# A change to a kernel

A Trainium2 kernel in Tile. Each change is traced through the code before it is run; then its result is given, and at the end why.

## The inputs

From the reference program:

~~~python
D_MODEL = 1024
BATCH = 1
SEQ = 256
DEPTH = 1
CONV_CH = D_MODEL // 2
CONV_WIDTH = 31
DA_HEADS = 4
DA_HEAD_DIM = 64
DA_V_DIM = 2 * DA_HEAD_DIM
ATTN_W = DA_HEADS * DA_V_DIM
N_BRANCH = 2
COL_CONV = 2 * CONV_CH
COL_Q = DA_HEADS * 2 * DA_HEAD_DIM
COL_K = DA_HEADS * 2 * DA_HEAD_DIM
COL_V = ATTN_W
COL_GATE = N_BRANCH * D_MODEL
IN_COLS = COL_CONV + COL_Q + COL_K + COL_V + COL_GATE
N_GROUPS = 4
EXPERTS_PER_GROUP = 8
N_EXPERTS = N_GROUPS * EXPERTS_PER_GROUP
TOP_K_IN_GROUP = 2
D_EXPERT = D_MODEL // 2
Q_BLOCK = 128
ROW_BLOCK = 128
EPS = 1e-6
HEAD_DIM = 64
GROUP_WIDTH = D_MODEL // 4
MIX_WIDTH = 4 * GROUP_WIDTH
N_GROUP_HEADS = GROUP_WIDTH // HEAD_DIM
SHORT_CONV_K = 3
DSWA_CONFIGS = ((128, 1), (512, 4), (2048, 16))
POOL_WINDOWS = (2, 4, 8, 16)
POOL_GROUP = GROUP_WIDTH // len(POOL_WINDOWS)
ROPE_THETA = 500000.0
ROPE_DIM = HEAD_DIM // 4
MEM_LEN = 256
XA_HEADS = 4
XA_HEAD_DIM = D_MODEL // XA_HEADS
D_FF = ((8 * D_MODEL // 3 + 127) // 128) * 128
def setup_inputs(seed=0):
    out = dict(first_inputs(seed))
    for name, value in second_inputs(seed + 1).items():
        if name != "x":
            out[name + "_2"] = value
    return out
def setup_inputs(seed=0):
    import zlib
    import numpy as np
    out = dict(_drawn_inputs(seed))
    spreads = {}
    factors = {'conv_ln_b': 2.8,
     'lambda_q1': 3.451,
     'b_router_group': 3.178,
     'b_router_expert': 3.179,
     'g_mix_2': 3.519,
     'b_forget_2': 64.0,
     'pool_scale_2': 8.0,
     'g_xa_2': 8.0,
     'g_mem_2': 8.0,
     'g_ffn_2': 18.015}
    for name, (base, spread) in spreads.items():
        noise = np.random.default_rng([zlib.crc32(name.encode()), seed]).standard_normal(out[name].shape)
        drawn = base * np.exp(spread * noise) if base else spread * noise
        out[name] = __import__('jax').numpy.asarray(drawn.astype(out[name].dtype))
    for name, factor in factors.items():
        out[name] = (out[name] * factor).astype(out[name].dtype)
    return out
~~~

## The kernel

This version passes the check below. Parts that the changes do not touch are left out, as marked.

~~~python
import math
from contextlib import ExitStack
import numpy as np
import concourse.bass as bass
import concourse.tile as tile
from concourse import mybir
from concourse.bass import ds
F32 = mybir.dt.float32
F32R = mybir.dt.float32r
I32 = mybir.dt.int32
AF = mybir.ActivationFunctionType
OP = mybir.AluOpType
AX = mybir.AxisListType
PSUM = bass.MemoryType.PSUM
P = 128
T = 256
D = 1024
KT = D // P
# ... lines 19 to 29 left out
KV_PLACE = {36: 2, 52: 2}
# ... lines 31 to 35 left out
LAST = 14
BRANCH_AT = 8
NATURAL = 1
ATT = (2, 1)
# ... lines 40 to 58 stand in the diff
        self.at = {}
        n = 0
        for name, w in spec:
            self.at[name] = (n, w)
            n += w
        self.n = n
PAR = Cols(
# ... lines 66 to 77 left out
def pack_constants():
    c = np.zeros((P, CON.n), np.float32)
    def put(name, a):
        o, w = CON.at[name]
        c[:, o : o + w] = a
    i = np.arange(P)
    put("tri", i[:, None] < i[None, :])
    diag = np.where(i[None, :] <= i[:, None], 0.0, NEG)
    put("causal", np.concatenate([np.zeros((P, P)), diag], 1))
    d = np.arange(T)[:, None] - np.arange(T)[None, :]
    m = ((d <= 128).astype(int) + (d % 4 == 0) + (d % 16 == 0)) * (d >= 0)
    dil = np.concatenate([np.where(m[P:] > 0, 0.0, NEG), m[:P, :P], m[P:]], 1)
    put("iota", np.arange(CAP)[None, :])
    put("rev4", np.arange(4, 0, -1)[None, :])
    put("rev32", np.arange(32, 0, -1)[None, :])
# ... lines 93 to 111 left out
def blocks_N(w):
    return w.reshape(KT, P, 512).transpose(1, 0, 2).reshape(P, -1)
# ... lines 114 to 117 left out
def pack(x):
# ... lines 119 to 123 left out
    def chan(v):
        return v.reshape(-1, P).T
    put("g_attn", chan(f["attn_norm_g"][0]))
    put("g_ffn1", chan(f["ffn_norm_g"][0]))
    put("taps", f["conv_dw_w"][0].reshape(31, 4, P).transpose(2, 1, 0).reshape(P, 124))
# ... lines 129 to 131 left out
    put("q_g", np.tile(f["q_norm_g"][0], 2)[:, None])
    put("k_g", np.tile(f["k_norm_g"][0], 2)[:, None])
    put("sub_g", f["subln_g"][0][:, None])
    lam = np.concatenate([f["lambda_q1"][0], f["lambda_q2"][0], f["lambda_k1"][0], f["lambda_k2"][0]])
    put("b_r", np.concatenate([f["b_router_group"][0], f["b_router_expert"][0]])[None, :])
    wr = np.concatenate([f["w_router_group"][0], f["w_router_expert"][0]], 1)
    put("w_r", wr.reshape(KT, P, 36).transpose(1, 0, 2).reshape(P, -1))
# ... lines 139 to 143 left out
    put("sconv", f["w_sconv_2"][0].reshape(3, 2, P).transpose(2, 1, 0).reshape(P, 6))
    put("ffconv", f["w_ffconv_2"][0].reshape(3, 2, NFF, P).transpose(3, 2, 1, 0).reshape(P, -1))
    o, _ = PAR.at["b_f"]
    par[:8, o] = np.tile(f["b_forget_2"][0], 2)
    w2 = f["w_in_2"][0]
    wf = w2[:, 2304:2308]
    put("w_f", np.concatenate([wf, wf], 1).reshape(KT, P, 8).transpose(1, 0, 2).reshape(P, 64))
    wp = f["w_pool_2"][0].reshape(2, P, 64)
    put("w_pool", wp.transpose(1, 0, 2).reshape(P, 128))
    wi = f["w_in"][0]
    ub = blocks_T(wi[:, :1024]).reshape(P, 2, 4, 1024).transpose(0, 2, 1, 3).reshape(P, -1)
    gb = blocks_T(wi[:, 2560:]).reshape(P, 2, 8, 1024).transpose(0, 2, 1, 3).reshape(P, -1)
    w1 = chunks(
        ub, blocks_N(wi[:, 1024:1536]), blocks_N(wi[:, 1536:2048]), blocks_N(wi[:, 2048:2560]), gb,
        blocks_T(f["w_attn_out"][0], 256), blocks_T(f["w_conv_out"][0], 256), blocks_T(f["w_out"][0]),
# ... lines 159 to 173 stand in the diff
        "par": par,
        "con": con,
        "dil": dil,
        "lam": np.ascontiguousarray(np.broadcast_to(lam, (P, 256))),
        "ident": np.eye(P, dtype=np.float32),
        "gfin": np.ascontiguousarray(np.broadcast_to(f["g_final_2"], (P, D))),
        "w1": w1,
        "w2": w2,
        "wkv": chunks(blocks_T(wk[:, :1024]), blocks_N(wk[:, 1024:1536]), blocks_N(wk[:, 1536:])),
        "wup": chunks(blocks_T(f["w_up_2"][0]).reshape(P, 2, NFF, 1024).transpose(0, 2, 1, 3).reshape(P, -1)),
        "wdn": chunks(f["w_down_2"][0].reshape(NFF, P, D).transpose(1, 0, 2).reshape(P, -1)),
        "mem": f["mem_2"][0],
        "memT": np.ascontiguousarray(f["mem_2"][0].T),
        "pos": np.ascontiguousarray(f["positions_2"][0].reshape(2, P).T),
        "we": we,
        "eye": np.ascontiguousarray(
            np.broadcast_to(np.eye(N_EXP, dtype=np.float32).reshape(N_EXP, 1, N_EXP), (N_EXP, P, N_EXP))
# ... lines 191 to 193 left out
class Rows:
    def __init__(self, at):
        self.at = at
    def __getitem__(self, index):
        return self.at(index[1])[:, index[2]]
class Net:
    def __init__(self, ctx, tc, io, out, probe=None):
        self.ctx, self.tc, self.nc, self.io, self.out = ctx, tc, tc.nc, io, out
# ... lines 202 to 204 left out
        self.blocks = []
# ... lines 206 to 209 left out
        self.horizon = 0
# ... lines 211 to 213 left out
    def t(self, pool, shape, tag, dt=F32, bufs=None):
        kw = {} if bufs is None else {"bufs": bufs}
        return pool.tile(shape, dt, tag=tag, name=self.nm(tag), **kw)
    def bank(self):
        return self.t(self.ps, [P, 512], "ps")
    def k1(self, dt=F32):
        return self.t(self.scratch, [P, T], "k1", dt, K1)
    def k2(self, dt=F32):
        return self.t(self.scratch, [P, 2 * T], "k2", dt, K2)
    def spawn(self, gen, delay=0):
        th = [gen, delay]
        self.threads.append(th)
        return th
# ... lines 227 to 233 left out
    def tick(self):
        for th in list(self.threads):
            if th[1] > 0:
                th[1] -= 1
                continue
            try:
                n = next(th[0])
                th[1] = (n or 1) - 1
            except StopIteration:
                self.threads.remove(th)
    def finish(self, *ths):
        while any(th in self.threads for th in ths):
            for th in ths:
                if th in self.threads:
                    try:
                        next(th[0])
                    except StopIteration:
                        self.threads.remove(th)
# ... lines 252 to 257 left out
    def release(self, *slots):
        for s in slots:
            self.free_slots.append(s[0])
        self.pump()
    def load_next(self):
        key, src = self.coming.pop(0)
        s = self.slot()
        if key == ("w1", 0):
            for c in (slice(0, 1024), slice(1024, 2048)):
                self.nc.sync.dma_start(s[1][:, c], src[:, c])
        else:
            self.nc.sync.dma_start(s[1][:], src)
        self.loaded[key] = s
    def pump(self, limit=None):
        if limit is not None:
            self.limit = limit
        while self.coming and len(self.loaded) < self.limit and self.free_slots:
            self.load_next()
    def take(self, key):
        while key not in self.loaded:
            assert self.coming and self.free_slots, (key, len(self.loaded))
            self.load_next()
        return self.loaded[key][1]
    def done(self, key):
        self.release(self.loaded.pop(key))
# ... lines 283 to 289 stand in the diff
        w = self.take(key)[:, half * 1024 : half * 1024 + 1024]
        r = lambda a: a.rearrange("p (k c) -> p k c", **dict(zip("kc", shape)))
        done = lambda: self.done(key) if last else None
        self.horizon -= 1
        if full:
            self.staged.append((None, (r(w),), done))
# ... lines 296 to 298 left out
        if (key, half) == (("w1", 0), 0):
            self.nc.vector.tensor_copy(hi, w)
        else:
            self.nc.scalar.activation(hi, w, AF.Copy)
# ... lines 303 to 305 left out
        self.staged.append((low, (r(hi), r(lo)), lambda: self.release(s)))
    def complete(self):
        low, parts, release = self.staged.pop(0)
        if low:
            low()
        self.splits.append((parts, release))
    def next_block(self):
        self.fill_splits()
        if not self.splits:
            if not self.staged:
                self.split_next()
            self.complete()
        return self.splits.pop(0)
    def fill_splits(self):
        for _ in range(len(self.staged)):
            self.complete()
        while len(self.splits) + len(self.staged) < AHEAD + 1 and self.horizon > 0 and self.free_slots:
            self.split_next()
    def par(self, name, j=0, w=1):
        o, _ = PAR.at[name]
# ... lines 326 to 336 left out
        for _ in range(3):
# ... lines 338 to 345 left out
        for tt in range(2):
# ... lines 347 to 356 left out
        for tt in range(2):
# ... lines 358 to 365 left out
    def hilo(self, hi, lo, src, scale=None):
        nc = self.nc
        if scale is None:
            nc.scalar.activation(hi, src, AF.Copy)
            nc.vector.tensor_tensor(lo, src, hi.bitcast(F32), OP.subtract)
        else:
            nc.scalar.activation(hi, src, AF.Copy, scale=scale)
            nc.vector.scalar_tensor_tensor(lo, src, scale, hi.bitcast(F32), OP.mult, OP.subtract)
    def mm3(self, out, l, r, start, stop, **kw):
        mm = self.nc.tensor.matmul
        mm(out, l[0], r[0], start=start, stop=False, **kw)
        mm(out, l[0], r[1], start=False, stop=False, **kw)
        mm(out, l[1], r[0], start=False, stop=stop, **kw)
    def projT(self, out, w, h, ks, col=0, start=None, stop=None):
        for k in ks:
            a = k == ks[0] if start is None else start and k == ks[0]
            z = k == ks[-1] if stop is None else stop and k == ks[-1]
            c = slice(col, col + P)
            if len(w) == 1:
                self.nc.tensor.matmul(out, w[0][:, k, c], h[2][:, k, :], start=a, stop=z)
            else:
                self.mm3(out, (w[0][:, k, c], w[1][:, k, c]), (h[0][:, k, :], h[1][:, k, :]), a, z)
    def nextT(self, out, h):
        w, release = self.next_block()
        self.projT(out, w, h, range(KT))
        release()
    def firstT(self, out, h):
        w, release = self.next_block()
        for n, (a, b) in enumerate(((0, 0), (0, 1), (1, 0))):
            for k in range(KT):
                self.nc.tensor.matmul(out, w[a][:, k, :], h[b][:, k, :], start=n + k == 0, stop=n == 2 and k == KT - 1)
        release()
    def partT(self, outs, h, first, rest):
        ws = []
        for o in outs:
            ws.append(self.next_block())
            self.projT(o, ws[-1][0], h, first, stop=False)
            yield None
        self.before_rest()
        for i, (o, (w, release)) in enumerate(zip(outs, ws)):
# ... lines 406 to 425 stand in the diff
        return [a[1][:].rearrange("p (k t) -> p k t", t=T) for a in s], s
    def norm_begin(self, gname):
        n = type("Norm", (), {})()
        n.h, n.slots = self.pair()
        n.g = gname
        n.sum = self.t(self.sm, [P, T], "sq_sum", bufs=2)
# ... lines 432 to 435 left out
    def norm_high(self, n, src, i):
        self.nc.scalar.activation(n.h[0][:, i, :], src, AF.Copy, scale=self.par(n.g, i))
        n.sq[i] = self.k1() if n.sq else n.sum
        self.nc.scalar.activation(n.sq[i][:], src, AF.Square)
    def norm_low(self, n, src, i):
        self.nc.vector.scalar_tensor_tensor(
            n.h[1][:, i, :], src, self.par(n.g, i), n.h[0][:, i, :].bitcast(F32), OP.mult, OP.subtract
        )
        if n.sq[i] is not n.sum:
            self.nc.vector.tensor_tensor(n.sum[:], n.sum[:], n.sq[i][:], OP.add)
    def norm_piece(self, n, src, i):
        self.norm_high(n, src, i)
        yield
        self.norm_low(n, src, i)
    def norm_end(self, n):
        st = self.bank()
        self.stat(st, n.sum, True, True)
# ... lines 453 to 456 left out
    def build(self):
# ... lines 458 to 467 left out
        self.xT = self.cp.tile([P, KT, T], F32, name="xT")
# ... lines 469 to 472 left out
        io = self.io
        xv = io["xT"].rearrange("(i p) t -> p i t", p=P)
        first = PAR.at["g_ffn1"][0]
        nc.scalar.dma_start(self.params[:, :first], io["par"][:, :first])
        for q in range(2):
            nc.sync.dma_start(self.xT[:, 4 * q : 4 * q + 4, :], xv[:, 4 * q : 4 * q + 4, :])
        nc.scalar.dma_start(self.ident[:], io["ident"])
        nc.gpsimd.memset(self.ones[:], 1.0)
        nc.scalar.activation(self.t(self.sm, [P, 2], "var")[:, :1], self.ones[:, :1], AF.Copy)
        full = lambda n: [((n, j), io[n][j]) for j in range(io[n].shape[0])]
        tb, nb, kb = (8, P), (2, 512), (4, 256)
        b1 = self.queue("w1", [tb] * 8 + [nb] * 12 + [tb] * 16 + [kb] * 8 + [tb] * 8)
        bm = self.queue("wkv", [tb] * 8 + [nb] * 8)
        self.blocks = []
        at = 0
        for i in range(0, 56, 4):
            n = KV_PLACE.get(i, 0)
# ... lines 490 to 497 stand in the diff
            if j >= LAG:
                self.blocks += dn[j - LAG : j - LAG + 1]
        self.blocks += dn[NFF - LAG :]
        names = ("w1", "wkv", "w2", "wup", "wdn")
        loads = {k: v for n in names for k, v in full(n)}
# ... lines 503 to 515 stand in the diff
            self.block1()
            self.experts()
            self.block2()
    def block1(self):
# ... lines 520 to 522 left out
        ts = nc.vector.tensor_scalar
        act = nc.scalar.activation
        mm = nc.tensor.matmul
# ... lines 526 to 528 left out
        halves = ((0, slice(0, P)), (1, slice(P, P + T)))
        two = lambda a: a[:].rearrange("p (a t) -> p a t", a=2)
# ... lines 531 to 533 left out
        first = PAR.at["g_ffn1"][0]
        nc.sync.dma_start(self.params[:, first:], self.io["par"][:, first:])
        nc.sync.dma_start(lam_p, self.io["lam"])
        nc.sync.dma_start(self.consts[:], self.io["con"])
        nc.sync.dma_start(self.pos[:], self.io["pos"])
# ... lines 539 to 541 left out
        for i in range(KT):
            act(h[0][:, i, :], xT[:, i, :], AF.Copy, scale=self.par("g_attn", i))
        def low(ks):
            for i in ks:
# ... lines 546 to 550 left out
        for _ in range(2):
# ... lines 552 to 606 left out
        added, last = [0], [None]
# ... lines 608 to 614 left out
        def taps(k):
            for _ in range(min(k, len(pending))):
                at = next((n for n, p in enumerate(pending) if p[0] != last[0]), 0)
# ... lines 618 to 668 left out
        self.kv = self.memory_keys()
# ... lines 670 to 718 left out
        for j in range(2):
            keys(8 + 4 * j)
            pq = [self.bank(), self.bank()]
            for b, _ in enumerate(self.projN(pq, h)):
                if b == 3:
                    qk = self.spawn(normed(j, pq))
                self.tick()
        keys(16)
        pv = [self.bank(), self.bank()]
# ... lines 728 to 730 left out
        for b, _ in enumerate(self.projN(pv, h)):
# ... lines 732 to 786 left out
        def attended(a_hl):
# ... lines 788 to 814 left out
            four = lambda a: a[:].rearrange("p (a b) -> p a b", a=4)
# ... lines 816 to 866 left out
        def watch():
            nonlocal a_slot, c_slot
            self.finish(qk) if qk in self.threads else None
            heads = []
# ... lines 871 to 899 left out
        def finish(mark):
            while mark not in marks or marks[mark] in self.threads:
                self.tick()
# ... lines 903 to 906 left out
        for q in range(4):
            w, release = self.next_block()
# ... lines 909 to 933 left out
        for q in range(4):
            w, release = self.next_block()
# ... lines 936 to 966 left out
        outs = []
# ... lines 968 to 981 left out
    def route(self, pool, raw, rn, res):
        nc = self.nc
        tt_ = nc.vector.tensor_tensor
        ts = nc.vector.tensor_scalar
        red = nc.vector.tensor_reduce
        act = nc.scalar.activation
        mm = nc.tensor.matmul
# ... lines 989 to 997 left out
        for tt in range(2):
            nc.tensor.transpose(pl[:, tt * 36 : tt * 36 + 36], raw[:36, tt * P : tt * P + P], self.ident[:36, :36])
        for tt in range(2):
# ... lines 1001 to 1033 left out
        w2 = tl([P, 2])
# ... lines 1035 to 1045 left out
        for tt in range(2):
            ts(w[:, tt, :], o1[:, tt, :], w1[:, tt : tt + 1], None, OP.mult)
        for tt in range(2):
# ... lines 1049 to 1062 left out
    def overflow(self, h2, w, rk, cnt, cmax):
        tc, nc = self.tc, self.nc
        mm = nc.tensor.matmul
# ... lines 1066 to 1075 left out
    def overflow_expert(self, h2, wo, cnt, g, e):
        tc, nc = self.tc, self.nc
        mm = nc.tensor.matmul
        pool = self.sm
        n = nc.values_load(cnt[0:1, ds(4 * g + e, 1)], min_val=0, max_val=T)
        with tc.If(n > CAP):
            one = pool.tile([P, 1, N_EXP], F32, name=self.nm("one"), tag="one", bufs=1)
            nc.sync.dma_start(one[:], self.io["eye"][ds(4 * g + e, 1)].rearrange("o p c -> p o c"))
            we = pool.tile([P, 2], F32, name=self.nm("we"), tag="over_w", bufs=1)
            sel = pool.tile([P, 2, N_EXP], F32, name=self.nm("sel"), tag="over_sel", bufs=1)
            nc.vector.tensor_tensor(sel[:], wo[:], one[:].to_broadcast([P, 2, N_EXP]), OP.mult)
            nc.vector.tensor_reduce(we[:], sel[:], AX.X, OP.add)
            ks, banks, pt = [self.k2() for _ in range(4)], [self.bank() for _ in range(4)], self.bank()
            def load(j, t):
                nc.sync.dma_start(t[:], self.io["we"][ds(g, 1), j, :, ds(512 * e, 512)].rearrange("o p c -> p (o c)"))
                return t
            for k in range(KT):
                hk = ks[k % 2]
# ... lines 1094 to 1096 left out
                for m in range(2):
                    t = load(8 * m + k, ks[2 + m])
                    for tt in range(2):
                        mm(banks[2 * m + tt][:], hk[:, tt * P : tt * P + P], t[:], start=k == 0, stop=k == 7)
            hT, a, th = ks[:2], ks[2], ks[3]
            for tt in range(2):
                nc.scalar.activation(a[:], banks[tt][:], AF.Copy)
                nc.scalar.activation(th[:], a[:], AF.Tanh, scale=0.5)
                nc.vector.scalar_tensor_tensor(th[:], th[:], 1.0, a[:], OP.add, OP.mult)
                nc.vector.tensor_scalar(a[:], banks[2 + tt][:], we[:, tt : tt + 1], None, OP.mult)
                nc.vector.tensor_tensor(a[:], a[:], th[:], OP.mult)
                for f in range(4):
                    nc.tensor.transpose(pt[:, f * P : f * P + P], a[:, f * P : f * P + P], self.ident[:])
# ... lines 1110 to 1116 stand in the diff
                                banks[i][:, tt * P : tt * P + P], wd[:, i * P : i * P + P], hT[tt][:, f * P : f * P + P],
                                start=f + tt == 0, stop=f == 3, skip_group_check=True,
                            )
                for i in range(4):
                    x = self.xT[:, 4 * half + i, :]
                    nc.vector.tensor_tensor(x, x, banks[i][:, :T], OP.add)
    def angles(self, pool):
        nc = self.nc
        ts = nc.vector.tensor_scalar
# ... lines 1126 to 1133 left out
        for name, shift in (("cos", 0.25), ("sin", 0.0)):
            n = pool.tile([P, 2, 8], F32, name=name + "_n")
            r = pool.tile([P, 2, 8], F32, name=name)
            ts(n[:], a[:], 1.0 / (2 * math.pi), shift, OP.mult, OP.add)
            ts(n[:], n[:], 12582912.0, None, OP.add)
            ts(n[:], n[:], -12582912.0, None, OP.add)
# ... lines 1140 to 1142 left out
            if shift:
                ts(r[:], r[:], math.pi / 2, None, OP.add)
            ts(r[:], r[:], 3.1415925, -3.1415925, OP.min, OP.max)
            nc.scalar.activation(r[:], r[:], AF.Sin)
            res.append(r)
# ... lines 1148 to 1151 left out
        self.mem = slot[1][:].rearrange("p (k t) -> p k t", t=T)
# ... lines 1153 to 1157 left out
        for tt in range(2):
# ... lines 1159 to 1169 left out
    def memory_keys(self):
# ... lines 1171 to 1173 left out
        for i in range(8):
# ... lines 1175 to 1177 left out
            w, release = self.next_block()
            for q in range(4):
                if q:
                    yield
                self.projT(o, w, (None, None, self.mem), (2 * q, 2 * q + 1), start=q == 0, stop=q == 3)
            release()
# ... lines 1184 to 1192 left out
        def keep(n, outs):
            for tt in range(2):
                nc.scalar.activation(
                    self.mv[:, tt, n * 512 : n * 512 + 512], outs[tt][:], AF.Copy, scale=self.mem_rn[:, tt : tt + 1]
# ... lines 1197 to 1199 left out
        for n in range(2):
            outs = [self.bank(), self.bank()]
            for b in range(4):
                w, release = self.next_block()
                for j in range(2):
                    k = 2 * b + j
# ... lines 1206 to 1229 stand in the diff
            oh[:].rearrange("p (t e r) -> p t e r", t=2, e=4),
            rk[:, :, 4 * g : 4 * g + 4].unsqueeze(3).to_broadcast([P, 2, 4, CAP]),
            self.con("iota").unsqueeze(1).unsqueeze(1).to_broadcast([P, 2, 4, CAP]), OP.is_equal,
        )
        return oh
    def experts(self):
        tc, nc = self.tc, self.nc
        mm = nc.tensor.matmul
        act = nc.scalar.activation
        stt = nc.vector.scalar_tensor_tensor
        tt_ = nc.vector.tensor_tensor
        xT = self.xT
        ident = self.ident[:]
        xflat = xT[:].rearrange("p i t -> p (i t)")
# ... lines 1244 to 1247 left out
        def routing():
            raw = self.k1()
            act(raw[:36, :], self.logits[:36, :T], AF.Copy)
# ... lines 1251 to 1269 left out
        for i in range(4 * KV_PLACE[52]):
            next(self.kv)
            self.tick()
            if i == NATURAL:
                nat = self.spawn(natural())
        self.finish(*self.threads)
        w, rk = res["w"], res["rk"]
        def one_hots(g):
            es = slice(4 * g, 4 * g + 4)
            oh = self.one_hot(rk, g) if g else res["oh"]
            ohw = self.k1()
            four = lambda a: a[:].rearrange("p (t e r) -> p t e r", t=2, e=4)
            tt_(four(ohw), four(oh), w[:, :, es].unsqueeze(3).to_broadcast([P, 2, 4, CAP]), OP.mult)
            return oh, ohw
        flat = lambda a, tt: a[:, tt * P : tt * P + P]
        def gather_half(oh, q):
            pg = self.bank()
            for j in range(4):
                k = 4 * q + j
                for tt in range(2):
                    mm(pg[:, j * P : j * P + P], h2[:, tt, k * P : k * P + P], flat(oh, tt), start=tt == 0, stop=tt == 1)
            x = self.k2()
            act(x[:], pg[:], AF.Copy)
            return x
        def gather_back(ohw):
# ... lines 1295 to 1297 left out
            back = self.k1()
            act(back[:], ps[:, :T], AF.Copy)
            return back
        def gather(g):
            oh, ohw = one_hots(g)
            xg = [gather_half(oh, q) for q in range(2)]
# ... lines 1304 to 1316 stand in the diff
                xg, back = nxt
            else:
                oh, ohw = one_hots(0)
                xg = [gather_half(oh, 0)]
# ... lines 1321 to 1327 stand in the diff
                if g == 0 and j == 4:
                    xg.append(gather_half(oh, 1))
                    back = gather_back(ohw)
                if g == 0 and j == BRANCH_AT:
                    self.overflow(h2, w, rk, res["cnt"], res["cmax"])
                    self.pump(RING[3])
                    pgu.append(self.bank())
                t = self.take(("e", g, j))
                for e in range(4):
                    mm(
# ... lines 1338 to 1341 left out
            th = self.k2()
# ... lines 1343 to 1350 left out
            hT = self.k2()
            act(hT[:], pt[:], AF.Copy)
            pd = [self.bank(), self.bank()]
            if g == 7:
# ... lines 1355 to 1365 stand in the diff
                down(g, j)
            for n in range(2):
                yb = self.k2()
                act(yb[:], pd[n][:], AF.Copy)
                for q in range(2):
                    py = self.bank()
                    for i in range(2):
                        c = (2 * q + i) * P
                        mm(py[:, i * T : i * T + T], yb[:, c : c + P], back[:], start=True, stop=True)
# ... lines 1375 to 1414 stand in the diff
    def block2(self):
        self.mixers()
        self.pump(RING[5])
# ... lines 1418 to 1420 left out
    def conv3(self, y, u, taps):
        stt = self.nc.vector.scalar_tensor_tensor
        self.nc.scalar.activation(y, u, AF.Copy, scale=taps[:, 2:3])
# ... lines 1424 to 1426 left out
    def project(self, h, gname, k=0, first=(), rest=()):
# ... lines 1428 to 1433 left out
        outs = [self.bank()[:, :T] for _ in range(k)]
        for i in self.partT(outs, h, first, rest):
            if i is not None:
                last = self.spawn(residual(i, outs[i]))
            self.tick()
        for i in range(k, 8):
            o = self.bank()[:, :T]
            self.nextT(o, h)
            last = self.spawn(residual(i, o))
            self.tick()
        self.finish(last)
        return n
    def mixers(self):
        nc = self.nc
        mm = nc.tensor.matmul
        act = nc.scalar.activation
        ts = nc.vector.tensor_scalar
        stt = nc.vector.scalar_tensor_tensor
        tt_ = nc.vector.tensor_tensor
        ident = self.ident[:]
        cp = self.cp
        halves = ((0, slice(0, P)), (1, slice(P, P + T)))
        n = self.n_mix
        h, rn, rb = n.h, n.rn, n.rb
        self.spawn(self.norm_end(n))
        s1, s2, s3 = self.slot(), self.slot(), self.slot()
        qk = s1[1][:, :1024].rearrange("p (a b c) -> p a b c", a=2, b=8)
# ... lines 1461 to 1463 left out
        def rotary(pq):
            for tt in range(2):
                act(qk[:, tt].rearrange("p a b -> p (a b)"), pq[tt][:], AF.Copy, scale=rn[:, tt : tt + 1])
            yield
            cb, sb = [a[:].unsqueeze(2).to_broadcast([P, 2, 8, 8]) for a in (self.cos, self.sin)]
            r1, r2 = qk[:, :, :, 0:8], qk[:, :, :, 8:16]
            rt = self.k2()[:].rearrange("p (i a b c) -> p i a b c", i=4, a=2, b=8)
# ... lines 1471 to 1478 left out
            for tt in range(2):
                for j in range(4):
                    nc.tensor.transpose(
                        pts[tt][:, j * P : j * P + P], qk[:, tt, 2 * j : 2 * j + 2, :].rearrange("p a b -> p (a b)"), ident
                    )
# ... lines 1484 to 1495 stand in the diff
        row = lambda i: s3[1][:8, i * T : i * T + T]
        left, right = row(0), [row(i) for i in (1, 2, 4, 3)]
        dil = s3[1][:, 5 * T : 5 * T + 640]
        nc.sync.dma_start(dil, self.io["dil"])
        def forget():
            wf = self.k1(F32R)
            self.hilo(wf[:, :64], wf[:, 64:128], self.par("w_f", 0, 64))
# ... lines 1503 to 1505 left out
            for k in range(KT):
                self.mm3(
                    pf[:8, :T], (w_f[:, 0, k, :], w_f[:, 1, k, :]), (h[0][:, k, :], h[1][:, k, :]), k == 0, k == KT - 1
# ... lines 1509 to 1512 left out
            ts(z, z, self.par("b_f")[:8], None, OP.add)
# ... lines 1514 to 1517 left out
            ts(u, e, 1.0, None, OP.add)
# ... lines 1519 to 1535 left out
        def attend(kind, hd):
            src = (qkT, fqk)[kind]
            j = 4 * kind + hd
            rows = slice(64 * (hd % 2), 64 * (hd % 2) + 64)
            q, k = src[rows, hd // 2, :], src[rows, 2 + hd // 2, :]
            s = self.bank()
            last = kind == 0
            mm(s[:, :P], q[:, :P], k[:, :P], start=True, stop=last)
            if kind:
                mm(s[:, :P], left[:, :P], right[hd][:, :P], start=False, stop=True)
            mm(s[:, P : P + T], q[:, P:], k, start=True, stop=last)
            if kind:
                mm(s[:, P : P + T], left[:, P:], right[hd], start=False, stop=True)
            yield
            p = self.k2()
            mx = self.t(self.sm, [P, 2], "mx2")
            for tt, sl in halves:
                mask = self.con("causal", P, P) if tt == 0 else (self.con("causal") if kind else dil[:, :T])
                nc.vector.tensor_tensor_reduce(p[:, sl], s[:, sl], mask, 1.0, -3e38, OP.add, OP.max, mx[:, tt : tt + 1])
            ts(mx[:], mx[:], -0.125, None, OP.mult)
            yield
            for tt, sl in halves:
                kw = {"accum_out": den[:, tt, j : j + 1]} if kind else {}
                act(p[:, sl], p[:, sl], AF.Exp, scale=0.125, bias=mx[:, tt : tt + 1], **kw)
            yield
            if not kind:
                for tt, sl in halves:
                    stt(p[:, sl], p[:, sl], 1.0, dil[:, T:][:, sl], OP.mult, OP.mult, accum_out=den[:, tt, j : j + 1])
                yield
            pt = self.bank()
            for b in range(3):
                nc.tensor.transpose(pt[:, b * P : b * P + P], p[:, b * P : b * P + P], ident)
            yield
            pT = self.k2()
            act(pT[:, :384], pt[:, :384], AF.Copy)
            yield
            if not po:
                po.extend([self.bank(), self.bank()])
            cs = slice(64 * j, 64 * j + 64)
# ... lines 1575 to 1596 stand in the diff
        def means(i, pp):
            pad = [self.k2()[:, : 16 + T] for _ in range(2)]
            nc.gpsimd.memset(pad[0][:, :16], 0.0)
            nc.gpsimd.memset(pad[1][:, :16], 0.0)
            own = self.k1()
            tt_(pad[0][:, 16:], pp, rb[:], OP.mult)
            yield
            act(own[:], pad[0][:, 16:], AF.Copy)
            cur, w = 0, 1
            for _ in range(2 * i + 1):
# ... lines 1607 to 1610 left out
            zp = self.k1()
# ... lines 1612 to 1614 left out
            ts(zp[:, 16:], zp[:, 16:], self.con("winv", i, 1), None, OP.mult)
            tt_(zp[:], zp[:], own[:], OP.subtract)
            yield
            py = self.bank()
            for g in range(2):
                rows = slice(64 * g, 64 * g + 64)
                mm(py[rows, :T], self.par("w_pool", 64 * i, 64)[rows], zp[rows, :], start=True, stop=True)
            yield
            act(m_hi[:, 6 + i, :], py[:, :T], AF.Copy, scale=self.par("p_scale", i))
            yield
            stt(m_lo[:, 6 + i, :], py[:, :T], self.par("p_scale", i), m_hi[:, 6 + i, :].bitcast(F32), OP.mult, OP.subtract)
        self.finish(fg)
        shorts = []
        for i in range(2):
            if i % 2 == 0:
                pp = self.bank()
# ... lines 1631 to 1637 stand in the diff
            tt_(
                hb[:].rearrange("p (a t) -> p a t", a=2), pa[:].rearrange("p (a t) -> p a t", a=2),
                rb[:].unsqueeze(1).to_broadcast([P, 2, T]), OP.mult,
            )
            ch = self.k1()
# ... lines 1643 to 1645 left out
            y = self.k1()
            for _ in self.conv3(y[:], ch[:], self.par("sconv", 3 * i, 3)):
                yield
            tt_(y[:], y[:], hb[:, T:], OP.mult)
            yield
            act(m_hi[:, i, :], y[:], AF.Copy)
            yield
            tt_(m_lo[:, i, :], y[:], m_hi[:, i, :].bitcast(F32), OP.subtract)
# ... lines 1654 to 1662 stand in the diff
            shorts.append(self.spawn(short(i, pa, pc)))
            self.tick()
        def attended():
            while any(th in self.threads for th in heads):
                yield
            nc.vector.reciprocal(den[:], den[:])
            on = [self.k2(), self.k2()]
# ... lines 1670 to 1680 left out
            parts = [(slice(tt * P, tt * P + P), pts[tt][:].rearrange("p (j t) -> p j t", j=4)) for tt in range(2)]
            for sl, pt in parts:
                act(m_hi[:, 2:6, sl], pt, AF.Copy)
            yield
# ... lines 1685 to 1692 stand in the diff
        def first_products():
            self.n_xa = self.project(m_hl, "g_xa", MIX_PART, (0, 1, 6, 7), (2, 3, 4, 5))
        self.before_rest = lambda: self.finish(out)
        first_products()
        self.release(s1, s2, s3)
        self.release(*m_slots)
        self.probe("x3", self.xT[:])
    def cross(self):
        nc = self.nc
        mm = nc.tensor.matmul
        act = nc.scalar.activation
        ts = nc.vector.tensor_scalar
        tt_ = nc.vector.tensor_tensor
        n = self.n_xa
        h, rn, rb = n.h, n.rn, n.rb
        o_hl, o_slots = self.pair()
        three = lambda a: a[:].rearrange("p (j t) -> p j t", j=2)
        def head(hd, pq):
            q = self.k2()
            tt_(three(q), three(pq), rb[:].unsqueeze(1).to_broadcast([P, 2, T]), OP.mult)
            yield
            s = self.bank()
            for tt in range(2):
                for j in range(2):
                    mm(
# ... lines 1718 to 1723 left out
            ts(mx[:], mx[:], -0.0625, None, OP.mult)
# ... lines 1725 to 1752 left out
            two = slice(2 * hd, 2 * hd + 2)
# ... lines 1754 to 1756 left out
        heads = []
        for hd in range(4):
            pq = self.bank()
# ... lines 1760 to 1774 left out
    def feed_forward(self):
# ... lines 1776 to 1778 left out
        tt_ = nc.vector.tensor_tensor
# ... lines 1780 to 1827 left out
        def products(js, ws, fh, tt, cs=(0, 1)):
# ... lines 1829 to 1843 left out
        def by_token():
            for q in range(4):
# ... lines 1846 to 1850 left out
                act(xn[:, tt, c * P : c * P + 512], pt[:], AF.Copy)
                yield
        def sums(tt, c, ss):
            x = xn[:, tt, c * 512 : c * 512 + 512]
            stt(x, acc[tt][c][:], 0.5, x, OP.mult, OP.add)
            act(self.k2()[:], x, AF.Square, accum_out=ss[:, c : c + 1])
# ... lines 1857 to 1870 left out
        for j in range(NFF):
            raise_(j)
            if j == LAG:
                self.spawn(by_token())
# ... lines 1875 to 1877 left out
            lower(j)
        js = list(range(NFF - LAST_PAIRS, NFF))
        ws, fh = take_pairs(js)
# ... lines 1881 to 1888 stand in the diff
            sums(0, c, ss)
        y = scale_of(ss)
        for c in range(2):
            o = self.k2()
# ... lines 1893 to 1895 left out
        for c in range(2):
            two(1, c, 0, n + 1)
            sums(1, c, ss)
        o = [self.k2(), self.k2()]
# ... lines 1900 to 1902 left out
        act(o[1][:], o[1][:], AF.Copy, scale=y)
        for c in range(2):
            give(1, c, o[c])
def trainium_kernel(tc, io, out, probe=None):
    with ExitStack() as ctx:
        Net(ctx, tc, io, out, probe).build()
def kernel(**inputs):
# ... lines 1910 to 1913 left out
    io = {
# ... lines 1915 to 1918 left out
    with tile.TileContext(nc) as tc:
        trainium_kernel(tc, io, out)
    r = _run(nc, [arrays], core_ids=[0])
    return np.ascontiguousarray(r.results[0]["out_0_dram"])[None]
~~~

## The check

Each version is built for the chip and then run in the instruction-level simulator with its race detector on. The run must end, and the outputs must be finite and agree with the reference within bounds. A version can fail by a data race, a semaphore race, a deadlock, NaN or inf, wrong values, a read of memory that it has not written, or a refusal by the build. The simulator fills memory that was never written with NaN and refuses most reads of bytes that still belong to an earlier tile. Tile gives a tile its slot at its first write; tiles of one tag take their slots in the order in which the code first writes them, while other ready work may be reordered; a deadlock over slots is found when the kernel is built.

## Change 1, to the kernel above

~~~diff
--- before.py
+++ after.py
@@ -40,19 +40,16 @@
 LNY = (1, 1, 1, 1, 1, 1, 1)
 SQ_ACT = 0
 QN_ACT = 0
-AHEAD_OF_LAST = (1, 4)
 MEM_AT = 12
 FILL = 1
-MOE_KV = 8
-MOE_AT = 6
+MOE_KV = {4: 4, 6: 8}
 RANK = 4
-V_PLACE = 3
+EARLY = 2
 MIX_PART = 3
 XA_PART = 4
 FULL = [('w1', 8), ('w1', 9), ('w1', 11), ('w1', 13), ('w1', 15), ('w1', 17), ('w1', 19)]
 NACT = 0
 ACT_EVERY = 2
-KV_EARLY = sum(KV_PLACE.values()) + MOE_KV
 LAM_INIT = 0.8 - 0.6 * math.exp(-0.3 * 0)
 class Cols:
     def __init__(self, spec):
@@ -159,15 +156,18 @@
     )
     w2 = f["w_in_2"][0]
     pa = blocks_T(w2[:, :768]).reshape(P, 3, 2, 1024).transpose(0, 2, 1, 3).reshape(P, -1)
+    qk, va = blocks_N(w2[:, 768:1280]), blocks_N(np.concatenate([w2[:, 1280:1536], w2[:, 2048:2304]], 1))
+    in_turn = [a[:, 1024 * b : 1024 * b + 1024] for b in range(EARLY) for a in (qk, va)]
     w2 = chunks(
-        blocks_N(w2[:, 768:1280]), blocks_N(np.concatenate([w2[:, 1280:1536], w2[:, 2048:2304]], 1)),
+        *in_turn, qk[:, 1024 * EARLY :], va[:, 1024 * EARLY :],
         blocks_T(w2[:, 1536:2048]), blocks_T(w2[:, 2308:]), pa,
         blocks_T(f["w_out_2"][0]), blocks_T(f["w_xq_2"][0]), blocks_T(f["w_xo_2"][0]),
     )
     wk = f["w_xkv_2"][0]
     eg, eu, ed = f["w_gate_e"][0], f["w_up_e"][0], f["w_down_e"][0]
     four = lambda a, k, n: a.reshape(8, 4, k, P, n, 512).transpose(0, 4, 2, 3, 1, 5).reshape(8, k * n, P, 2048)
-    we = np.concatenate([four(eg, KT, 1), four(eu, KT, 1), four(ed, 4, 2)], 1)
+    quarters = ed.reshape(8, 4, 2, 2, P, 4, 256).transpose(0, 5, 2, 4, 3, 1, 6).reshape(8, 8, P, 2048)
+    we = np.concatenate([four(eg, KT, 1), four(eu, KT, 1), quarters], 1)
     con, dil = pack_constants()
     arrays = {
         "xT": np.ascontiguousarray(f["x"][0].T),
@@ -283,7 +283,7 @@
     def queue(self, name, shapes):
         n = len(shapes)
         return [
-            ((name, j // 2), j % 2, s, j % 2 == 1 or j == n - 1, (name == "wkv" and j < KV_EARLY) or (name, j) in FULL) for j, s in enumerate(shapes)
+            ((name, j // 2), j % 2, s, j % 2 == 1 or j == n - 1, name == "wkv" or (name, j) in FULL) for j, s in enumerate(shapes)
         ]
     def split_next(self):
         key, half, shape, last, full = self.blocks.pop(0)
@@ -406,20 +406,22 @@
             self.projT(o, w, h, rest, start=False)
             release()
             yield i
+    def block_N(self, outs, h, b):
+        w, release = self.next_block()
+        for j in range(2):
+            k = 2 * b + j
+            for tt in range(2):
+                s = slice(tt * P, tt * P + P)
+                if len(w) == 1:
+                    self.nc.tensor.matmul(outs[tt][:], h[2][:, k, s], w[0][:, j, :], start=k == 0, stop=k == 7)
+                else:
+                    self.mm3(
+                        outs[tt][:], (h[0][:, k, s], h[1][:, k, s]), (w[0][:, j, :], w[1][:, j, :]), k == 0, k == 7
+                    )
+        release()
     def projN(self, outs, h):
         for b in range(4):
-            w, release = self.next_block()
-            for j in range(2):
-                k = 2 * b + j
-                for tt in range(2):
-                    s = slice(tt * P, tt * P + P)
-                    if len(w) == 1:
-                        self.nc.tensor.matmul(outs[tt][:], h[2][:, k, s], w[0][:, j, :], start=k == 0, stop=k == 7)
-                    else:
-                        self.mm3(
-                            outs[tt][:], (h[0][:, k, s], h[1][:, k, s]), (w[0][:, j, :], w[1][:, j, :]), k == 0, k == 7
-                        )
-            release()
+            self.block_N(outs, h, b)
             yield
     def pair(self):
         s = [self.slot(F32R), self.slot(F32R)]
@@ -490,8 +492,7 @@
             self.blocks += bm[at : at + n] + b1[i : i + 4]
             at += n
         w2 = self.queue("w2", [nb] * 8 + [tb] * 36)
-        late = KV_EARLY + V_PLACE
-        self.blocks += bm[at:late] + w2[:20] + bm[late:] + w2[20:]
+        self.blocks += bm[at:] + w2
         up, dn = self.queue("wup", [tb] * 2 * NFF), self.queue("wdn", [(1, D)] * NFF)
         for j in range(NFF):
             self.blocks += up[2 * j : 2 * j + 2]
@@ -503,13 +504,17 @@
         self.coming = [(k, loads[k]) for k in dict.fromkeys(b[0] for b in self.blocks)]
         kv_early = sum(KV_PLACE.values())
         n1 = 26 + kv_early // 2
-        of_experts = [(("e", g, j), io["we"][g, j]) for g in range(8) for j in range(24)]
-        i = 24 * MOE_AT + 16
-        n2 = n1 + (MOE_KV + 1) // 2
-        n, m = AHEAD_OF_LAST
-        of_kv, early = self.coming[n1:n2], self.coming[n2 : n2 + n]
-        m = len(of_experts) - m
-        self.coming[n1 : n2 + n] = of_experts[:i] + of_kv + of_experts[i:m] + early + of_experts[m:]
+        of_experts = [[(("e", g, j), io["we"][g, j]) for j in range(24)] for g in range(8)]
+        mixed, at = [], n1
+        for g, e in enumerate(of_experts):
+            n = MOE_KV.get(g, 0) // 2
+            mixed += e[:16] + self.coming[at : at + n]
+            at += n
+            if g == 7:
+                mixed += self.coming[at : at + EARLY]
+                at += EARLY
+            mixed += e[16:]
+        self.coming[n1:at] = mixed
         with tc.manual_schedule():
             self.horizon = 52 + sum(KV_PLACE.values())
             self.pump(2)
@@ -1110,7 +1115,10 @@
                 nc.vector.tensor_copy(hT[tt][:], pt[:])
             for half in range(2):
                 for f in range(4):
-                    wd = load(16 + 4 * half + f, ks[2 + f % 2])
+                    wd = ks[2 + f % 2]
+                    for q in range(2):
+                        src = self.io["we"][ds(g, 1), 16 + 4 * half + 2 * q + f // 2, :, ds(1024 * (f % 2) + 256 * e, 256)]
+                        nc.sync.dma_start(wd[:, q * T : q * T + T], src.rearrange("o p c -> p (o c)"))
                     for i in range(4):
                         for tt in range(2):
                             mm(
@@ -1206,24 +1214,15 @@
                     for tt in range(2):
                         ts = slice(tt * P, tt * P + P)
                         kw = dict(start=k == 0, stop=k == KT - 1)
-                        if len(w) == 1:
-                            nc.tensor.matmul(outs[tt][:], self.mem[:, k, ts], w[0][:, j, :], **kw)
-                        else:
-                            self.mm3(
-                                outs[tt][:], [a[:, k, ts] for a in self.mem_hl], [a[:, j, :] for a in w], **kw
-                            )
+                        nc.tensor.matmul(outs[tt][:], self.mem[:, k, ts], w[0][:, j, :], **kw)
                         if not (j and tt):
                             yield
                 release()
                 if b == 3:
                     self.after(0, lambda n=n, outs=outs: keep(n, outs))
+                if n and b == 3:
+                    self.release(self.mem_slot)
                 yield
-        self.release(*self.mem_slots)
-    def memory_split(self):
-        self.mem_hl, self.mem_slots = self.pair()
-        for q in range(4):
-            self.hilo(*[a[:, 2 * q : 2 * q + 2, :] for a in self.mem_hl], self.mem[:, 2 * q : 2 * q + 2, :])
-        self.release(self.mem_slot)
     def one_hot(self, rk, g):
         oh = self.k1()
         self.nc.vector.tensor_tensor(
@@ -1304,13 +1303,16 @@
             return xg, gather_back(ohw)
         self.limit = 0
         def down(g, j):
-            n, f = j // 4, j % 4
+            q = j // 2
             t = self.take(("e", g, 16 + j))
-            for e in range(4):
-                mm(
-                    pd[n][32 * e : 32 * e + 32, :], hT[:, f * P + 32 * e : f * P + 32 * e + 32],
-                    t[:, 512 * e : 512 * e + 512], start=f == 0, stop=f == 3,
-                )
+            for i in range(2):
+                f = 2 * (j % 2) + i
+                for e in range(4):
+                    mm(
+                        pd[q // 2][32 * e : 32 * e + 32, q % 2 * T : q % 2 * T + T],
+                        hT[:, f * P + 32 * e : f * P + 32 * e + 32], t[:, 1024 * i + T * e : 1024 * i + T * e + T],
+                        start=q % 2 + f == 0, stop=f == 3, skip_group_check=True,
+                    )
             self.done(("e", g, 16 + j))
         for g in range(8):
             if g:
@@ -1321,7 +1323,7 @@
             pgu = [self.bank()]
             if g:
                 pgu.append(self.bank())
-            if g == MOE_AT:
+            if g == 6:
                 self.pump(LAST)
             for j in range(16):
                 m, k = j // 8, j % 8
@@ -1355,11 +1357,9 @@
                 self.release(h2_slot)
                 self.pump(RING[4])
                 break
-            if g == MOE_AT:
-                for _ in range(4 * MOE_KV):
-                    next(self.kv)
-                    self.tick()
-                self.memory_split()
+            for _ in range(4 * MOE_KV.get(g, 0)):
+                next(self.kv)
+                self.tick()
             if g == 1:
                 self.cos, self.sin = self.angles(self.cp)
             for j in range(8):
@@ -1375,40 +1375,42 @@
                     s = slice((2 * n + q) * 512, (2 * n + q) * 512 + 512)
                     tt_(xflat[:, s], xflat[:, s], py[:], OP.add)
         n2 = self.n_mix = self.norm_begin("g_mix")
-        def back_half(n):
-            yb = self.k2()
-            act(yb[:], pd[n][:], AF.Copy)
-            yield
-            pys = []
-            for q in range(2):
-                py = self.bank()
-                for i in range(2):
-                    c = 2 * q + i
-                    mm(py[:, i * T : i * T + T], yb[:, c * P : c * P + P], back[:], start=True, stop=True)
-                pys.append(py)
-            yield
-            for q in range(2):
-                s = slice((2 * n + q) * 512, (2 * n + q) * 512 + 512)
-                tt_(xflat[:, s], xflat[:, s], pys[q][:], OP.add)
-            ks = range(4 * n, 4 * n + 4)
-            for k in ks:
+        def back_quarter(q):
+            yb = self.k1()
+            act(yb[:], pd[q // 2][:, q % 2 * T : q % 2 * T + T], AF.Copy)
+            yield
+            py = self.bank()
+            for i in range(2):
+                mm(py[:, i * T : i * T + T], yb[:, i * P : i * P + P], back[:], start=True, stop=True)
+            yield
+            s = slice(q * 512, q * 512 + 512)
+            tt_(xflat[:, s], xflat[:, s], py[:], OP.add)
+            for k in (2 * q, 2 * q + 1):
                 self.norm_high(n2, xT[:, k, :], k)
-            for k in ks:
+            for k in (2 * q, 2 * q + 1):
                 self.norm_low(n2, xT[:, k, :], k)
+        self.horizon = 2 * EARLY
+        self.fill_splits()
+        self.fill_splits()
+        self.pq, self.pv = [[self.bank(), self.bank()] for _ in range(2)]
+        def early(outs, b):
+            self.block_N(outs, n2.h, b)
+            self.tick()
         for j in range(8):
             down(7, j)
+            if j == 7:
+                self.horizon = len(self.blocks)
+            if j % 2:
+                last = self.spawn(back_quarter(j // 2))
+                self.tick()
             if j == 3:
-                self.horizon = 2 * AHEAD_OF_LAST[0]
-                self.spawn(back_half(0))
-            self.tick()
-            if j >= 3:
-                self.fill_splits()
-        last = self.spawn(back_half(1))
-        for i in range(4 * V_PLACE):
-            next(self.kv)
-            self.tick()
-            if i == 3:
-                self.horizon = len(self.blocks)
+                early(self.pq, 0)
+            elif j == 4:
+                early(self.pv, 0)
+            elif j == 6:
+                self.tick()
+        early(self.pq, 1)
+        early(self.pv, 1)
         self.finish(last)
         self.horizon = len(self.blocks)
         self.probe("x2", xT[:])
@@ -1484,12 +1486,12 @@
             yield
             for tt in range(2):
                 act(qkT[:, :, tt * P : tt * P + P], pts[tt][:].rearrange("p (j t) -> p j t", j=4), AF.Copy)
-        pq = [self.bank(), self.bank()]
-        for b, _ in enumerate(self.projN(pq, h)):
+        pq, pv = self.pq, self.pv
+        for b in range(EARLY, 4):
+            self.block_N(pq, h, b)
             if b == 3:
                 rope = self.spawn(rotary(pq))
             self.tick()
-        pv = [self.bank(), self.bank()]
         def keep_v():
             for tt in range(2):
                 act(v[:, tt, :], pv[tt][:], AF.Copy, scale=rn[:, tt : tt + 1])
@@ -1575,22 +1577,23 @@
             mm(po[0][:, cs], pT[:, 0:P], v[:, 0, cs], start=True, stop=True)
             mm(po[1][:, cs], pT[:, P : 2 * P], v[:, 0, cs], start=True, stop=False)
             mm(po[1][:, cs], pT[:, 2 * P : 3 * P], v[:, 1, cs], start=False, stop=True)
-        for b, _ in enumerate(self.projN(pv, h)):
-            if b == 0:
+        for b in range(EARLY, 4):
+            self.block_N(pv, h, b)
+            if b == EARLY:
                 fg = self.spawn(forget())
             if b == 3:
                 self.after(0, keep_v)
-                self.finish(rope)
-                heads = [self.spawn(attend(0, 0))]
             self.tick()
+        heads = []
         for j in range(4):
             if j % 2 == 0:
                 pq = self.bank()
             o = pq[:, j % 2 * T : j % 2 * T + T]
             self.nextT(o, h)
             self.after(0, lambda j=j, o=o: tt_(fqk[:, j, :], o, rb[:], OP.mult))
-            if j < 3:
-                heads.append(self.spawn(attend(0, j + 1)))
+            if j:
+                self.finish(rope)
+                heads.append(self.spawn(attend(0, j - 1)))
             self.tick()
         m_hl, m_slots = self.pair()
         m_hi, m_lo = m_hl
@@ -1631,7 +1634,7 @@
             o = pp[:, i * T : i * T + T]
             self.nextT(o, h)
             shorts.append(self.spawn(means(i, o)))
-            heads.append(self.spawn(attend(1, i)))
+            heads.append(self.spawn(attend(*((0, 3), (1, 0))[i])))
             self.tick()
         def short(i, pa, pc):
             hb = self.k2()
@@ -1654,9 +1657,11 @@
         for i in range(2):
             pa = self.bank()
             self.nextT(pa[:, :T], h)
-            heads.append(self.spawn(attend(1, 2 + i)))
+            heads.append(self.spawn(attend(1, 1 + i)))
             self.tick()
             self.nextT(pa[:, T:], h)
+            if i:
+                heads.append(self.spawn(attend(1, 3)))
             self.tick()
             pc = self.bank()
             self.nextT(pc[:, :T], h)
@@ -1685,8 +1690,6 @@
             for sl, pt in parts:
                 tt_(m_lo[:, 2:6, sl], pt, m_hi[:, 2:6, sl].bitcast(F32), OP.subtract)
         out = self.spawn(attended())
-        for _ in self.kv:
-            self.tick()
         while any(th in self.threads for th in shorts):
             self.tick()
         self.release(*n.slots)
@@ -1881,8 +1884,9 @@
         two = lambda tt, c, a, b: products(js[a:b], ws[a:b], fh[a:b], tt, (c,))
         act(self.t(self.sm, [P, 2], "var")[:, :1], self.ones[:, :1], AF.Sqrt)
         n = LAST_PAIRS - 1
-        for c in range(2):
-            two(0, c, 0, n)
+        for j in range(n):
+            for c in range(2):
+                two(0, c, j, j + 1)
         ss = self.t(self.sm, [P, 2], "xmx")
         for c in range(2):
             two(0, c, n, n + 1)
~~~

### Trace

1. The main hunks of the diff:
 - Constants: `MOE_KV = {4: 4, 6: 8}`, `EARLY = 2`; `V_PLACE` and `KV_EARLY` go.
 - `w2` packing interleaves `qk` and `va` blocks; expert down weights are packed as output quarters.
 - `queue`: every `wkv` block becomes a full fp32 block.
 - `block_N` is cut out of `projN`.
 - `self.blocks` and `self.coming` get a new order.
 - `overflow_expert` makes two DMAs into each `wd`.
 - `memory_keys` loses its split path and releases `mem_slot` itself.
 - `down` uses quarter columns of the `pd` banks.
 - Experts' tail: `back_quarter` (tag `k1`, one bank), `early` products into `self.pq`, `self.pv`.
 - `mixers` starts at block `EARLY`; heads move; the final `for _ in self.kv` goes.

2. Weight order. `in_turn` with `EARLY = 2` gives qk0, va0, qk1, va1, each 1024 wide, so chunk 0 is qk0|va0, chunk 1 is qk1|va1, chunk 2 is qk2|qk3, chunk 3 is va2|va3. The consumers call pq 0, pv 0, pq 1, pv 1, then pq 2, 3 and pv 2, 3. The two orders agree block for block.

3. Quarters. `ed` reshapes to (g, e, f_hi, f_lo, P, q, 256) and transposes to (g, q, f_hi, P, f_lo, e, 256). The chunk number is 2q + f_hi = j, and the column is 1024·f_lo + 256·e. `down` reads `t[:, 1024 * i + T * e ...]` with `f = 2 * (j % 2) + i`. Trip j=0: q=0, f=0, 1. Trip j=5: q=2, f=2, 3. Trip j=7: q=3, f=2, 3. All match. In overflow, output half h and q select chunk 16+4h+2q+f//2 at column 1024(f%2)+256e, 256 wide, which fills `wd` columns 0:256 and 256:512. These are the right bytes.

4. Do the accumulation flags of `pd` survive two groups in one bank? `start=q % 2 + f == 0` is true only for the even quarter's f=0, once in each 32-partition strip e. The Trainium skill's PSUM page says that such a start clears the bits of the whole bank on the written quadrant and leaves the data. The odd quarter begins with clear bits at columns 256:512, so its f=0 overwrites and its f=1..3 add. The even quarter has no matmul after that. Closed.

5. Memory keys. `bm` holds 16 blocks; 4 are placed by `KV_PLACE` and 12 by `MOE_KV`. A value block gives three yields inside and one after, so four `next` calls per block: 16 at g=4 and 32 at g=6. The last call stops at the final yield, after `self.after(0, ...)` and the release, and the following tick serves `keep`. `self.release(self.mem_slot)` stands after the last matmul that reads `self.mem`. Every block now has `len(w) == 1`, so the removed `mem_hl` branch has no user. Closed.

6. Load order. `n1 = 28`; g=4 inserts 2 chunks, g=6 inserts 4, g=7 inserts `EARLY = 2` chunks of `w2`, each between `e[:16]` and `e[16:]`. So `at` ends at 36, and 28:36 is exactly what is replaced. The code takes them at the same point, after the gate/up loop and before `down`.

7. The tail, traced by ticks. `back_quarter` has two yields, so three steps: A is the copy to `yb`; B is the `py` matmuls; C is the add to `xflat`, then `norm_high` and `norm_low` for k = 2q and 2q+1. Only step C writes `n2.h` for those k. A spawned thread has delay 0 and moves one step per tick, since a bare yield gives `(n or 1) - 1 = 0`.
 - j=0: `down(7, 0)`, no tick.
 - j=1: `down`, spawn quarter 0, tick 1: quarter 0 does A.
 - j=2: `down`, no branch applies, no tick.
 - j=3: `down`, spawn quarter 1, tick 2: quarter 0 does B, quarter 1 does A. Then `early(self.pq, 0)`.

8. Which bytes does `early(self.pq, 0)` read? It runs `self.block_N(outs, n2.h, b)` first and `self.tick()` after it. With b=0, j=0..1, k is 0 and 1. The `w2` blocks are split, because `FULL` lists only `w1` entries, so `mm3` reads `h[0][:, 0, s]`, `h[1][:, 0, s]` and the same for k=1. Step C of quarter 0 comes only at tick 3, inside `early` after these matmuls.

9. Could something between tick 2 and the matmuls advance the thread? `block_N` calls `next_block`, which calls `fill_splits`, `split_next` and `complete`; the printed bodies run `low`, `take` and `slot`, and none ticks. `down` calls `take`, `mm` and `done`, and `done` leads to `release` and `pump`, with no tick. `self.finish` is not called between. A few lines of `split_next` and `norm_begin` are left out, but `norm_begin` runs before the quarter's `xflat` sum exists, so it cannot supply the right `h` for k=0.

10. Could Tile order the reader after the writer? Dependences are tracked from the order in which code accesses a tile. The matmul comes first, so step C becomes a write after a read, and the matmul waits on no writer. `n2.h` is a fresh pair from `self.pair()` in `norm_begin`; its first writer for any k is the `norm_high(n2, xT[:, 0, :], 0)` in step C. At the matmul, the whole pair is unwritten under that name.

11. The other early calls. `early(self.pv, 0)` at j=4 follows tick 3, so k=0, 1 are written. Quarter 1 does B at tick 3 and C at tick 4, so `early(self.pq, 1)` and `early(self.pv, 1)` find k=2, 3 written. Only the first call is one step too soon.

12. Banks in the tail: `pd` 2, `pq` 2, `pv` 2, and a one-bank `py` per quarter. Six long-lived banks leave two of eight, and a `py` ends with its add. No cycle shows. In `mixers`, `self.finish(rope)` precedes the first `attend(0, 0)`; heads 0:0..3 and 1:0..3 are each spawned once.

13. Weighing. Layouts, flags, queues and counts agree. The read of `n2.h` at k=0, 1 before its first write is fixed by the tick count and holds on every schedule. The slot pair holds bytes of earlier tiles or none, so the likely first report is a refused read of a tile not yet written; wrong values would be the lesser alternative if the read were let through.

Verdict before the run: it reads memory that it has not written, or goes out of bounds (chance of passing: 6 in 100).

### Result

The version read memory that it had not written, or went out of bounds.

~~~text
RuntimeError: Attempt to read data for sbuf tensor slot20_653_4459 (id: 510) accessed memory that's potentially conflicting with
  - slot20_620_4296 (line 216, 
~~~

## Trying a fix

Step 8 of the trace names this read. `slot20_653_4459` is likely half of `n2.h`, and `slot20_620_4296`, to which `line 216` belongs, the slot's earlier tile; the message is cut there. Quarter 0 needs one more `tick` before `early(self.pq, 0)`; trip 2 can mirror trip 6.

~~~diff
--- before.py
+++ after.py
@@ -1408,5 +1408,5 @@
             elif j == 4:
                 early(self.pv, 0)
-            elif j == 6:
+            elif j in (2, 6):
                 self.tick()
         early(self.pq, 1)
~~~

Quarter 0 now does its copy at j=1, its `py` matmuls at j=2 and its norm writes at j=3, before `early(self.pq, 0)` reads k=0 and 1. Quarter 1 does its last step inside `early(self.pv, 0)`, still before k=2 and 3 are read. At most two quarters overlap, as before, so bank and `k1` demand hardly moves. The remaining risk is a fault in `mixers` or the slot order that this read hid. Chance of passing: 88 in 100.

The patched version passed the check.

The run confirms that one more `tick` at j=2 lets `early(self.pq, 0)` pass the check; the patched version was not run on a chip. The patch cures the fault and keeps all four calls of `early`. Quarter 0's `py` matmuls now stand before `down(7, 3)`, and its sum and norm writes before the first early product. A second `tick` at j=3, before `early(self.pq, 0)`, is another place. Which tile the message names stays a likely reading.

## Why change 1 failed

The deciding rule comes from the section "The check": most reads of bytes that still belong to an earlier tile are refused, this one among them. Tile takes its dependences from the order in which the code accesses a tile, so a writer placed later gives the reader nothing to wait for. Before the change, the first products on this pair stood in `mixers`, after the earlier ticks had already run every norm write.

On a chip (not run) the matmuls would multiply stale slot contents into `self.pq`, because the code places them ahead of the writes and Tile follows that order. This harms the result, not only the check.

The trace in hindsight. The verdict was right. Steps 7 and 8 decided it, and step 10 added that a later writer cannot order an earlier read. The recounted figures hold: `n1 = 28`, `at` ending at 36, 16 and 32 calls of `next(self.kv)`, six long-lived banks. The result settles the choice left in step 13: the read was refused, for bytes tied to an earlier tile. Step 9 rested partly on left-out lines of `split_next` and `norm_begin`; the message and the patched version, which adds one tick at j=2 and keeps the one at j=6, fit its reading. Step 5 took its four calls per block from the value blocks; the four blocks at g=4 are key blocks, whose last lines are left out, so the 16 there rests partly on lines that are not printed. The patched version passed, so no second fault showed.

To carry over. When a change issues matmuls early on data that a hand-ticked generator produces, count the ticks from its spawn to the reader and check that the step holding the writes has run before the reader is traced.
